# A change to a kernel

A Trainium2 kernel in raw Bass. Each change is traced through the code before it is run; then its result is given, and at the end why.

## The inputs

From the reference program:

~~~python
D_MODEL = 1024
BATCH = 1
SEQ = 1024
DEPTH = 1
DEC_BATCH = 8
DEC_SEQ = 16
PAST_LEN = 512
CHUNK = 64
N_META = 16
EPS = 1e-6
HGRN_HEADS = 4
HGRN_DK = 128
HGRN_DV = 128
HGRN_WIDTH = HGRN_HEADS * HGRN_DK
ATTN_HEADS = 8
KV_HEADS = 2
HEAD_DIM = 64
GQA_GROUP = ATTN_HEADS // KV_HEADS
ATTN_WIDTH = ATTN_HEADS * HEAD_DIM
KV_WIDTH = KV_HEADS * HEAD_DIM
WINDOW = 128
WINDOW_CHUNKS = WINDOW // CHUNK
MIX_WIDTH = HGRN_WIDTH + ATTN_WIDTH
NUM_BUCKETS = 32
MAX_DISTANCE = 128
N_GROUPS = 4
EXPERTS_PER_GROUP = 8
N_EXPERTS = N_GROUPS * EXPERTS_PER_GROUP
TOP_K = 2
D_FF_EXPERT = 512
MOE_BLOCK = 128
SPLITS = (HGRN_WIDTH, 2 * HGRN_WIDTH, 3 * HGRN_WIDTH, 4 * HGRN_WIDTH,
          4 * HGRN_WIDTH + ATTN_WIDTH, 4 * HGRN_WIDTH + ATTN_WIDTH + KV_WIDTH,
          4 * HGRN_WIDTH + ATTN_WIDTH + 2 * KV_WIDTH, 4 * HGRN_WIDTH + ATTN_WIDTH + 2 * KV_WIDTH + D_MODEL)
IN_COLS = 4 * HGRN_WIDTH + ATTN_WIDTH + 2 * KV_WIDTH + 2 * D_MODEL
~~~

The reference program's inputs, by name, type and shape:

~~~text
x_prompt: float32 [1, 1024, 1024]
x_sample: float32 [8, 16, 1024]
cache_swa_k: float32 [1, 8, 128, 2, 64]
cache_swa_v: float32 [1, 8, 128, 2, 64]
state_hgrn: float32 [1, 8, 4, 128, 128]
meta_tokens: float32 [16, 1024]
rel_bias_table: float32 [32, 8]
hgrn_lower_bounds: float32 [2, 512]
w_norm_mix: float32 [1, 1024]
w_in: float32 [1, 1024, 4864]
hgrn_out_norm: float32 [1, 128]
q_norm: float32 [1, 64]
k_norm: float32 [1, 64]
attn_sinks: float32 [1, 8]
w_branch: float32 [1, 1024, 1024]
w_out: float32 [1, 1024, 1024]
w_norm_ffn: float32 [1, 1024]
w_router_group: float32 [1, 1024, 4]
b_router_group: float32 [1, 4]
w_router_expert: float32 [1, 1024, 32]
b_router_expert: float32 [1, 32]
w_expert_gate: float32 [1, 32, 1024, 512]
w_expert_up: float32 [1, 32, 1024, 512]
w_expert_down: float32 [1, 32, 512, 1024]
~~~

## The kernel

This version passes the check below. Parts that the changes do not touch are left out, as marked.

~~~python
from contextlib import ExitStack
import numpy as np
import concourse.bass as bass
from concourse import mybir
F32 = mybir.dt.float32
I32 = mybir.dt.int32
U32 = mybir.dt.uint32
U8 = mybir.dt.uint8
ALU = mybir.AluOpType
ACT = mybir.ActivationFunctionType
AX = mybir.AxisListType.X
ds = bass.ds
P = 128
D = 1024
KC = D // P
SEQ = 1024
PT = SEQ // P
ST = PT
MT = PT + 1
NT = PT + 1
STREAMS, SLEN = 8, 16
META = 16
TOK = SEQ + STREAMS * SLEN + META
H = 4
HW = H * P
AH, KVH, HD = 8, 2, 64
G = AH // KVH
WIN = 128
NE, NG, EPG = 32, 4, 8
# ... lines 30 to 44 left out
UNITS = NE // 4 * 3
# ... lines 46 to 52 left out
def host_constants():
    eye = np.eye(P, dtype=np.float32)
# ... lines 55 to 74 left out
    before = (s < t).astype(np.float32)
    stream_of = (np.arange(P)[:, None] // SLEN == np.arange(STREAMS)[None]).astype(np.float32)
    rows = np.broadcast_to(np.arange(P, dtype=np.float32), (P, P)).copy()
# ... lines 78 to 90 left out
    def sb(self, name, shape, dt=F32):
        return self.ctx.enter_context(self.nc.sbuf_tensor(name, shape, dt))
    def sem(self, name):
        return self.ctx.enter_context(self.nc.semaphore(name))
def project(nc, A, T, ps):
    with ExitStack() as ctx:
# ... lines 97 to 142 left out
        rows = lambda t: META if t == MT else P
        cols = lambda t: (t * P, t * P + rows(t))
# ... lines 145 to 147 left out
        T.used = [s_eye, s_vec, s_keep, s_rstd, s_xs, s_xt, s_xn, s_job, s_exp, s_f, s_kin, s_ln, s_save, s_tb, s_rv, s_vd] + x_in + w_in + s_free
# ... lines 149 to 253 left out
        def _(act):
# ... lines 255 to 279 left out
            for j, (b, kind, a, s) in enumerate(jobs):
# ... lines 281 to 286 left out
                if a == MT and kind in ("hv", "akv"):
                    dst = T.v if kind == "hv" else T.akv
# ... lines 289 to 389 left out
def recur(nc, A, T, ps):
    with ExitStack() as ctx:
# ... lines 392 to 402 left out
        S = m.sb("S", [P, HW])
# ... lines 404 to 425 left out
        s_o = m.sem("r_o")
# ... lines 427 to 439 left out
        sst, qm, vm = by_stream(T.kT), by_stream(T.qT), by_stream(T.bT)
# ... lines 441 to 448 left out
        T.s_states = s_sw
# ... lines 450 to 476 left out
        T.used_r = [s_const, s_eb, s_dl, s_dle, s_qe, s_kc, s_kd, s_kt, s_kdn, s_dd, s_e, s_qk, s_lv, s_m, s_ma, s_o, s_su,
                    s_s, s_sq, s_ss, s_r, s_y, s_yt, s_mx, s_out, s_zw, s_st, s_qm, s_vm, s_so, s_sn, s_sw, s_wgt, s_hg, s_he,
                    s_sg, s_gj, s_ge, s_gs, s_gw, s_aj, s_ac, s_aw] + s_xt
# ... lines 480 to 574 left out
            def tile(i, n):
                if isinstance(i, int) and i == PT - 1:
                    prepare(ST, 0, SLEN)
                else:
                    prepare(i + 1, 1 - n)
                output_gate(i)
# ... lines 581 to 594 left out
        def _(act):
# ... lines 596 to 632 left out
            def queries(i):
                act.wait_ge(s_aj, i + 1)
                if later(i, 1):
                    act.wait_ge(s_aw, 16 * i)
                act.copy(aqs, psa[:, :]).then_inc(s_ac, 1)
# ... lines 638 to 675 left out
            def tile(i, n):
                last = isinstance(i, int) and i == ST
                act.activation(ebl[:, n, :], heads(T.bT[:, i, :])[:, :, P - 1], ACT.Exp)
                for l in range(SLEVELS if last else LEVELS):
                    level(i, l)
                    if l == 0:
                        act.wait_ge(s_kt, i + 2)
                        if later(i, 1):
                            act.wait_ge(s_su, i + 1)
                        act.copy(kdn[:, :], psy[:, :]).then_inc(s_kdn, 1)
                        if later(i, 1):
                            squares(i - 1)
                    if l == 1 and later(i, 1):
                        merge_gate(i - 1, psg)
                    if l == 2 and later(i, 1):
                        scales(i - 1)
                        queries(i - 1)
                    if l == 3 and not last:
                        decays(i + 1, 1 - n)
                    if l == 4 and later(i, 1):
                        mixed(i - 1)
                    if l == 5:
                        output_gate(i)
                if last:
                    mixed(i - 1)
                    act.wait_ge(s_m, i * MD + SLEVELS + 1)
                    diagonal().then_inc(s_ma, 1)
                    queries(i)
                    output_gate(i)
                else:
                    far_levels(i)
# ... lines 707 to 714 left out
        def _(dve):
# ... lines 716 to 764 left out
            def square_sums(i):
                dve.wait_ge(s_sq, i + 1)
                dve.tensor_reduce(ss[:, :], heads(sq[:, :]), AX, ALU.add).then_inc(s_ss, 1)
# ... lines 768 to 786 left out
            def tile(i, n):
                last = isinstance(i, int) and i == ST
                levels = SLEVELS if last else LEVELS
                if last:
                    dve.wait_ge(s_o, PT)
                    dve.memset(near[:, :, :], 0.0)
                    dve.memset(M[:, :], 0.0)
                    dve.drain()
                for l in range(levels):
                    if l + 1 < levels:
                        difference(i, l + 1)
                    operands(i, l)
                    if l == 0 and later(i, 1):
                        dve.wait_ge(s_o, i)
                    if l < MD:
                        near_level(i, l)
                    if l == 1 and later(i, 1):
                        square_sums(i - 1)
                    if l == 2 and later(i, 1):
                        state(i - 1, 1 - n)
                    if l == 3 and later(i, 1):
                        outputs(i - 1)
                if last:
                    near_level(i, levels)
                else:
                    difference(i + 1, 0)
# ... lines 813 to 824 left out
        def _(pe):
# ... lines 826 to 853 left out
            def queries(i, b, k):
                if k == 0:
                    if isinstance(i, int) and i == 0:
                        pe.wait_ge(T.s_waq, 16)
                    if later(i, 1):
                        pe.wait_ge(s_ac, i)
                mm = pe.matmul(psa[:, :], XK(b, k), T.waq[:, k, :], start=(k == 0), stop=(k == KC - 1))
                if k == KC - 1:
                    mm.then_inc(s_aj, 1)
# ... lines 863 to 966 left out
def attend(nc, A, T, ps):
    with ExitStack() as ctx:
        m = Memory(nc, ctx)
        RW = KVH * HD
        SK = WIN + META + SLEN
        far, sink, window, bmeta, qgain, kgain, sfar = T.far, T.sink, T.window, T.bmeta, T.qgain, T.kgain, T.sfar
# ... lines 973 to 980 left out
        kss = m.sb("kss", [P, (MT + 1) * KVH])
        big = m.sb("big", [P, STREAMS * SK])
        kT = m.sb("kTall", [P, TOK])
# ... lines 984 to 990 stand in the diff
        pmT = m.sb("pmT", [P, P])
        one = m.sb("one", [P, KVH])
        mx = m.sb("mx", [P, AH])
        dens = m.sb("dens", [P, 2, AH])
        den = dens[:, 0, :]
        es = m.sb("es", [P, AH])
# ... lines 997 to 1009 left out
        s_p = m.sem("a_p")
# ... lines 1011 to 1014 left out
        s_ma = m.sem("a_ma")
# ... lines 1016 to 1024 stand in the diff
        pairs = lambda ap: ap.rearrange("p (k g) -> p k g", k=KVH)
        ksT = m.sb("ksT", [P, STREAMS, SK])
        wts = big[:, 0:STREAMS * SK].rearrange("p (j n) -> p j n", n=SK)
# ... lines 1028 to 1031 left out
        GJ = 3
        gb = m.sb("gb", [P, GJ, 512])
# ... lines 1034 to 1041 stand in the diff
        s_xt = [m.sem(f"a_xt{n}") for n in range(2)]
        s_gj = m.sem("a_gj")
# ... lines 1044 to 1053 left out
        def _(sp):
            sp.wait_ge(T.s_states, 16 * H)
            with nc.allow_non_contiguous_dma(reason="small tables"):
# ... lines 1057 to 1062 left out
                for cache, out in ((A.cache_swa_k, A.k_sample), (A.cache_swa_v, A.v_sample)):
                    sp.dma_start(out[0, :, 0:WIN - SLEN], cache[0, :, SLEN:WIN]).then_inc(s_out, 16)
                for h in range(AH):
                    rows = slice(h * SLEN, (h + 1) * SLEN)
                    sp.dma_start(sbias[rows, 0:WIN], bass.AP(V.tensor, h * RELS + 127, [[SKEW, SLEN], [1, WIN]])).then_inc(s_sb, 16)
                    sp.dma_start(sbias[rows, WIN + META:SK],
                                 bass.AP(V.tensor, h * RELS + 255, [[SKEW, SLEN], [1, SLEN]])).then_inc(s_sb, 16)
                sp.dma_start(sfar[:, 0:1], bass.AP(V.tensor, 0, [[RELS, AH], [0, SLEN], [1, 1]])).then_inc(s_sb, 16)
# ... lines 1071 to 1077 stand in the diff
                sp.dma_start(T.g_dram[t, :, 0:GJ * 512], gb[:, :, :].rearrange("p j n -> p (j n)")).then_inc(s_gw, 16)
            def load(t, number, buf):
# ... lines 1080 to 1083 left out
            with nc.allow_non_contiguous_dma(reason="small tables"):
                for j in range(STREAMS):
                    sp.dma_start(vmn[META:META + SLEN, j, :],
                                 T.akv[j * SLEN:(j + 1) * SLEN, ST, RW:2 * RW]).then_inc(s_sv, 16)
                    sp.dma_start(vmn[0:META, j, :], T.akv[0:META, MT, RW:2 * RW]).then_inc(s_sv, 16)
                sp.dma_start(A.v_prompt[0, 0].rearrange("w k d -> w (k d)"), T.akv[:, PT - 1, RW:2 * RW]).then_inc(s_out, 16)
                for j in range(STREAMS):
                    sp.dma_start(A.v_sample[0, j, WIN - SLEN:WIN].rearrange("w k d -> w (k d)"),
                                 T.akv[j * SLEN:(j + 1) * SLEN, ST, RW:2 * RW]).then_inc(s_out, 16)
                sp.wait_ge(s_k, 4)
                sp.dma_start(A.k_prompt[0, 0].rearrange("w k d -> w (k d)"), T.akv[:, PT - 1, 0:RW]).then_inc(s_out, 16)
                for j in range(STREAMS):
                    sp.dma_start(A.k_sample[0, j, WIN - SLEN:WIN].rearrange("w k d -> w (k d)"),
                                 T.akv[j * SLEN:(j + 1) * SLEN, ST, 0:RW]).then_inc(s_out, 16)
# ... lines 1098 to 1108 left out
            sp.wait_ge(s_o, PT)
# ... lines 1110 to 1113 left out
        def _(pool):
            w_in = A.w_in[0].rearrange("(k p) n -> p k n", p=P)
            pool.dma_start(wg[2][:, :, :], w_in[:, :, C_GA + 512:C_GA + D]).then_inc(s_wg[2], 16)
            pool.memset(one[:, :], 1.0)
            pool.memset(vm[:, :], 0.0).then_inc(s_z, 1)
            pool.drain()
# ... lines 1120 to 1129 stand in the diff
                                       one[:, :].unsqueeze(2).to_broadcast([P, KVH, META]), ALU.mult).then_inc(s_pm, 1)
            meta(0, first=True)
# ... lines 1132 to 1138 stand in the diff
        @block.scalar
        def _(act):
# ... lines 1141 to 1143 left out
            act.activation(qn[0:META, 0:RW], keys[0:META, MT, :], ACT.Square).then_inc(s_k, 1)
# ... lines 1145 to 1148 left out
            def norm(i):
# ... lines 1150 to 1152 left out
                act.activation(qss[:, :], qss[:, :], ACT.Exp, scale=-0.5).then_inc(s_ql, 1)
            def gate(number, j, bank):
                if j == 0 and (not isinstance(number, int) or number):
                    act.wait_ge(s_gw, 16 * number)
                act.wait_ge(s_gj, GJ * number + j + 1)
                act.activation(gb[:, j, :], ps[2 + bank][:, :], ACT.Exp, scale=-1.0).then_inc(s_ge, 1)
                act.drain()
                act.activation(gb[:, j, :], gb[:, j, :], ACT.Ln, bias=1.0)
                act.drain()
                act.activation(gb[:, j, :], gb[:, j, :], ACT.Exp, scale=-1.0).then_inc(s_gs, 1)
            def operands(i, n, reused=True):
                if reused:
                    act.wait_ge(s_s, (i - 1) * G)
# ... lines 1166 to 1172 left out
            def sample_operands():
                act.wait_ge(s_s, (PT - 1) * G)
                act.wait_ge(s_qt, ST + 1)
                act.copy(qs[:, ST % 2, :].rearrange("p (j g s) -> p g j s", g=G, s=SLEN),
# ... lines 1177 to 1184 stand in the diff
                    for k in range(KVH):
# ... lines 1186 to 1213 stand in the diff
            square(0)
            act.activation(kss[:, 0:NT * KVH], kss[:, 0:NT * KVH], ACT.Ln, scale=1.0 / HD, bias=T.eps[:, :])
            act.activation(kss[0:META, NT * KVH:], kss[0:META, NT * KVH:], ACT.Ln, scale=1.0 / HD, bias=T.eps[0:META, :])
            act.drain()
            act.activation(kss[:, 0:NT * KVH], kss[:, 0:NT * KVH], ACT.Exp, scale=-0.5)
            act.activation(kss[0:META, NT * KVH:], kss[0:META, NT * KVH:], ACT.Exp, scale=-0.5).then_inc(s_k, 1)
# ... lines 1220 to 1222 left out
            for n in range(3):
                act.wait_ge(s_ktp, n + 1)
                w = 512 if n < 2 else P + META
                act.copy(kT[:, 512 * n:512 * n + w], ps[(0, 1, 6)[n]][:, 0:w]).then_inc(s_kte, 1)
            act.drain()
            for n in range(2):
                act.copy(kw[:, n, 0:META], kT[:, SEQ + P:TOK])
            for n in range(2):
                act.wait_ge(s_sk, n + 1)
# ... lines 1232 to 1237 stand in the diff
                tile(2 * i - 1, 1)
                tile(2 * i, 0)
# ... lines 1240 to 1248 left out
            for n in range(2):
                act.copy(ptc[:, 4 * n:4 * n + 4, :], ps[4 + n][:, :].rearrange("p (j n) -> p j n", n=P))
# ... lines 1251 to 1260 stand in the diff
            dve.wait_ge(s_k, 1)
            dve.tensor_reduce(kss[:, 0:NT * KVH], sqk, AX, ALU.add)
            dve.tensor_reduce(kss[0:META, NT * KVH:], qn[0:META, 0:RW].rearrange("p (k n) -> p k n", n=HD), AX, ALU.add)
            dve.drain().then_inc(s_k, 1)
            dve.wait_ge(s_qq, 1)
            dve.tensor_reduce(qss[:, :], qsq.rearrange("p (h n) -> p h n", n=HD), AX, ALU.add).then_inc(s_qr, 1)
# ... lines 1267 to 1284 left out
            def square_sums(i):
                dve.wait_ge(s_qq, i + 1)
                dve.tensor_reduce(qss[:, :], qsq.rearrange("p (h n) -> p h n", n=HD), AX, ALU.add).then_inc(s_qr, 1)
            def queries(i):
                q = T.aq[:, i, :].rearrange("p (k g n) -> p k g n", k=KVH, n=HD)
                qq = qn[:, :].rearrange("p (g k n) -> p k g n", k=KVH, n=HD)
                if not isinstance(i, int) or i:
                    dve.wait_ge(s_qt, i)
                dve.wait_ge(s_ql, i + 1)
                dve.tensor_tensor(qq, q, pairs(qss[:, :]).unsqueeze(3).to_broadcast([P, KVH, G, HD]), ALU.mult)
                dve.drain()
                qh = qn[:, :].rearrange("p (h n) -> p h n", n=HD)
                dve.tensor_tensor(qh, qh, qgain[:, :].unsqueeze(1).to_broadcast([P, AH, HD]), ALU.mult)
                dve.drain().then_inc(s_qn, 1)
            def softmax(i, g, first=False):
                dve.wait_ge(s_s, i * G + g + 1)
                if g >= 2 or not first:
                    dve.wait_ge(s_pt, i * G + g - 1)
                    dve.wait_ge(s_pm, i * G + g - 1)
                for k in range(KVH):
                    h, raw, out = k * G + g, ps[k], sc[:, g % 2, k, :]
                    if first:
                        dve.tensor_tensor(out[:, 0:META], raw[:, 0:META], bmeta[:, h, :], ALU.add)
                        dve.memset(out[:, META:META + P], NEG)
                        dve.tensor_tensor(out[:, META + P:], raw[:, META + P:KEYS], bias[:, h, META + P:], ALU.add)
                    else:
                        dve.tensor_tensor(out, raw[:, 0:KEYS], bias[:, h, :], ALU.add)
                dve.drain()
                mg = pairs(mx[:, :])[:, :, g]
                dve.tensor_reduce(mg, sc[:, g % 2, :, :], AX, ALU.max)
                dve.drain()
# ... lines 1316 to 1346 stand in the diff
                              window[:, :].unsqueeze(1).to_broadcast([P, AH, 2 * P]), ALU.add)
# ... lines 1348 to 1358 stand in the diff
            dve.wait_ge(s_ss, 1)
            for n in range(3):
                js = slice(3 * n, min(3 * n + 3, STREAMS))
                w = js.stop - js.start
                dve.tensor_tensor(wts[:, js, :], ps[4 + n][:, 0:w * SK].rearrange("p (j n) -> p j n", n=SK),
                                  sbias[:, :].unsqueeze(1).to_broadcast([P, w, SK]), ALU.add)
            dve.drain()
            dve.tensor_reduce(mx[:, :], wts, AX, ALU.max)
            dve.drain()
            dve.tensor_scalar(mx[:, :], mx[:, :], sfar[:, 1:2], -1.0, ALU.max, ALU.mult).then_inc(s_ss, 1)
# ... lines 1369 to 1385 left out
            dve.tensor_tensor(T.mg[:, 0:512], T.gt[:, 0, 0, 0, :], T.gt[:, 0, 0, 1, :], ALU.add).then_inc(T.s_mg, 1)
            dve.wait_ge(s_ss, 8)
            for n in range(2):
                for k in range(KVH):
                    rows = slice(64 * k, 64 * k + 64)
                    src = ps[4 + n][rows, :].rearrange("p (j n) -> p j n", n=P)[:, :, 64 * k:64 * k + 64]
                    for c in range(2):
                        dve.tensor_tensor(on2[rows, 4 * n:4 * n + 4, 64 * c:64 * c + 64], src,
                                          den[rows, 4 * n:4 * n + 4].unsqueeze(2).to_broadcast([64, 4, 64]), ALU.mult)
# ... lines 1395 to 1404 stand in the diff
            def scores(i, g, n):
                if g or not isinstance(i, int) or i:
                    pe.wait_ge(s_m, i * G + g)
                if g == 0:
                    pe.wait_ge(s_qs, i + 1)
                for k in range(KVH):
                    rows = slice(64 * k, 64 * k + 64)
# ... lines 1412 to 1414 left out
            def gate(number, n, j, k):
                if k == 0:
                    if j == 0 and (not isinstance(number, int) or number):
                        pe.wait_ge(s_xt[n], 8 * (number - n) + 16 * n)
                    if j >= 2 or not isinstance(number, int) or number:
                        pe.wait_ge(s_ge, GJ * number + j - 1)
                own = isinstance(number, int) and number == 0
                x = xst[:, k // 4, k % 4 * P:(k % 4 + 1) * P] if own else xt[:, n, k * P:(k + 1) * P]
                mm = pe.matmul(ps[2 + (n + j) % 2][:, :], x, wg[j][:, k, :],
                               start=(k == 0), stop=(k == KC - 1))
                if k == KC - 1:
                    mm.then_inc(s_gj, 1)
# ... lines 1427 to 1433 stand in the diff
                        w = sc[:, g % 2, k, :]
                        pe.transpose(ps[4 + k][:, P:2 * P], w[:, META:META + P], T.eye[:, :])
                        last = pe.transpose(ps[4 + k][:, 2 * P:3 * P], w[:, META + P:], T.eye[:, :])
                    last.then_inc(s_pt, 1)
                    if g + 1 < G:
                        scores(i, g + 1, n)
# ... lines 1440 to 1446 stand in the diff
                        if g == G - 1 and f == FILL // 2 - 1:
                            pe.wait_ge(s_pm, i * G + G)
                            pe.wait_ge(s_pa, i * G + G)
                            if not first:
# ... lines 1451 to 1475 stand in the diff
                    gate(0, 0, j, k)
            first_gate(0)
# ... lines 1478 to 1484 left out
            pe.wait_ge(s_sc, 16)
            for j in range(STREAMS):
# ... lines 1487 to 1493 stand in the diff
            first_gate(2)
            tile(0, 0, first=True)
            with pe.Fori(1, PT // 2) as i:
                tile(2 * i - 1, 1)
# ... lines 1498 to 1505 stand in the diff
                    last = pe.matmul(ps[2 * c + g][:, :], T.mixT[:, 0, kk * P:(kk + 1) * P], (T.wb, T.wb1)[c][:, kk, :],
                                     start=(k == 0), stop=(k == H - 1))
                return last
            for j in range(STREAMS):
                for k in range(KVH):
                    rows = slice(64 * k, 64 * k + 64)
                    last = pe.matmul(ps[4 + j // 3][rows, (j % 3) * SK:(j % 3 + 1) * SK],
# ... lines 1513 to 1519 stand in the diff
            for j in range(STREAMS):
                last = pe.transpose(ps[4 + j // 4][:, (j % 4) * P:(j % 4 + 1) * P], wts[:, j, 0:WIN], T.eye[:, :])
            last.then_inc(s_ss, 1)
            pe.wait_ge(s_mo, PT)
            for j in range(STREAMS):
                last = pe.transpose(ps[6 + j // 4][0:META + SLEN, (j % 4) * P:(j % 4 + 1) * P],
# ... lines 1526 to 1532 stand in the diff
            for j in range(STREAMS):
                o = ps[4 + j // 4][:, (j % 4) * P:(j % 4 + 1) * P]
                pe.matmul(o, ptc[:, j, :], cv[:, j, :], start=True, stop=False)
# ... lines 1536 to 1542 stand in the diff
def merge(nc, A, T, ps):
    with ExitStack() as ctx:
        m = Memory(nc, ctx)
        at = lambda name, shape, offset, dt=F32: nc.alloc_sbuf_tensor_at(name, shape, dt, offset=offset)
        wb = [T.wb, T.wb1]
# ... lines 1548 to 1550 left out
        mg = T.mg
# ... lines 1552 to 1581 left out
        vm = tiny("o_vm", [P, 8])
# ... lines 1583 to 1630 left out
        def _(sp):
# ... lines 1632 to 1642 left out
            for s in range(STEPS):
                if here(s + 1):
                    gates(s + 1)
                if here(s - 2):
                    sp.wait_ge(s_h, s - 1)
                    dst = A.y_sample.rearrange("b s d -> (b s) d") if s - 2 == ST else A.y_prompt[0, (s - 2) * P:(s - 1) * P, :]
# ... lines 1649 to 1740 left out
        def _(dve):
# ... lines 1742 to 1750 left out
            def half(t, c):
                n = t % 2
                cols = slice(c * 512, c * 512 + 512)
# ... lines 1754 to 1770 left out
            def rows(t):
# ... lines 1772 to 1822 left out
            def residual(t):
                dve.wait_ge(s_po, t + 1)
                dve.wait_ge(s_hr[t % RING], 16 * (t // RING + 1))
                for c in range(2):
                    cols = slice(c * 512, c * 512 + 512)
# ... lines 1828 to 1914 left out
def experts(nc, A, T, ps):
    with ExitStack() as ctx:
# ... lines 1917 to 1953 left out
        shared = lambda g: unit_experts(3 * g)[1]
        @block.sync
        def _(sp):
            def gate(dst, e, sem):
                sp.dma_start(dst[:, :, :], A.w_expert_gate[0, e].rearrange("(p k) f -> p k f", k=KC)).then_inc(sem, 16)
            def up(dst, e, sem):
# ... lines 1960 to 1966 stand in the diff
                if u + 2 < UNITS:
                    sp.wait_ge(s_g, u + 1)
# ... lines 1969 to 2002 left out
        def _(act):
# ... lines 2004 to 2011 left out
            for u in range(UNITS + 1):
                if here(u):
# ... lines 2014 to 2018 left out
                    act.activation(act_[:, :], act_[:, :], ACT.Ln, bias=1.0)
# ... lines 2020 to 2026 stand in the diff
                    act.wait_ge(s_hp, u)
                    if u >= 2:
                        act.wait_ge(s_d, u - 1)
                    act.copy(hT[:, :], ps[6][:, :]).then_inc(s_hc, 1)
                    if j == 2 and u + 1 < UNITS:
                        act.wait_ge(s_u, u + 1)
                        act.dma_start(T.fu[:, :, :], A.w_expert_up[0, shared(g + 1)].rearrange("(p k) f -> p k f", k=KC)).then_inc(T.s_fu, 16)
                    if j == 0 and u < UNITS:
                        act.wait_ge(s_d, u)
                        act.dma_start(T.fd[:, :, :], A.w_expert_down[0, shared(g)].rearrange("(p k) f -> p k f", k=FF // P)).then_inc(T.s_fd, 16)
# ... lines 2037 to 2100 left out
        def _(pe):
# ... lines 2102 to 2114 left out
            for u in range(UNITS + 1):
# ... lines 2116 to 2142 left out
                if here(u - 1):
# ... lines 2144 to 2149 left out
                    for c in range(2):
                        cols = slice(c * 512, c * 512 + 512)
# ... lines 2152 to 2309 left out
        T = Names()
        ps = [ctx.enter_context(nc.psum_tensor(f"ps{i}", [P, 512], F32)) for i in range(8)]
        m = Memory(nc, ctx)
        T.eye = m.sb("eye", [P, P])
        T.eps = m.sb("eps", [P, 1])
        T.s_const = m.sem("s_const")
        T.s_whg = m.sem("whg_in")
        T.s_waq = m.sem("waq_in")
        T.s_aq0 = m.sem("aq0_in")
        T.s_aq = m.sem("aq_in")
        T.wnT = m.sb("wnT", [P, KC])
        T.ones, T.cum = m.sb("ones", [P, P]), m.sb("cum", [P, NE])
        T.slots, T.idx = m.sb("slots", [P, UNITS, 2]), m.sb("idx", [P, UNITS], I32)
        T.n_over, T.over_e, T.over_q = m.sb("n_over", [P, 1], I32), m.sb("over_e", [P, OVER], I32), m.sb("over_q", [P, OVER], I32)
        T.spare = m.sb("spare", [P, 36])
        internal = lambda name, shape: nc.dram_tensor(name, shape, F32, kind="Internal").ap()
        T.xn_dram = internal("xn_dram", [NT, P, D])
        T.g_dram = internal("g_dram", [NT, P, 2 * D])
        T.aq_dram = internal("aq_dram", [NT, P, AH * HD])
        T.x_dram = internal("x_dram", [NT * P, D])
        T.tab = internal("tab", [NT * P * NE, 2])
        at = lambda name, shape, offset, dt=F32: nc.alloc_sbuf_tensor_at(name, shape, dt, offset=offset)
        w_shape, d_shape = [P, KC, FF], [P, FF // P, D]
        T.eg = [at("eg0", w_shape, 149984), at("eg1", w_shape, 18400)]
        T.eu = [at("eu0", w_shape, 166368), at("eu1", w_shape, 34784)]
        T.ed = [at("ed0", d_shape, 117216), at("ed1", d_shape, 51168)]
        T.fg = [at("fg0", w_shape, 84448), at("fg1", w_shape, 133600)]
        T.fu, T.fd = at("fu", w_shape, 100832), at("fd", d_shape, 182752)
        T.s_eg, T.s_eu, T.s_ed = ([m.sem(f"e_{w}{n}") for n in range(2)] for w in ("wg", "wu", "wd"))
        T.s_fg = [m.sem(f"e_fg{n}") for n in range(2)]
        T.s_fu, T.s_fd = m.sem("e_fu"), m.sem("e_fd")
        T.s_slots = m.sem("e_slots")
        T.s_xs = [m.sem(f"e_xs{n}") for n in range(2)]
        T.s_add = m.sem("e_add")
        T.xs = at("xs", [P, 2, D], 199136)
        T.s_wg0 = m.sem("a_wg0")
        T.wg0 = at("wg0", [P, KC, 512], 84448)
        T.wg1 = at("wg1", [P, KC, 512], 212960)
        T.s_wg1 = m.sem("a_wg1")
        T.kgain, T.qgain = at("kgain", [P, HD], 141888), at("qgain", [P, HD], 142144)
        T.sink, T.sfar, T.far = at("sink", [P, AH], 142400), at("sfar", [P, 2], 142432), at("far", [P, AH], 142464)
        T.bmeta, T.window = at("bmeta", [P, AH, META], 142496), at("window", [P, 2 * P], 162368)
        T.s_tab = m.sem("a_tab")
        T.wb1, T.s_wb1 = at("wb1", [P, KC, 512], 84448), m.sem("wb1_in")
        T.wo = [at("wo0", [P, KC, 512], 182752), at("wo1", [P, KC, 512], 212960)]
        T.s_wo = [m.sem(f"m_wo{c}") for c in range(2)]
        T.gt, T.mg = at("gt", [P, 2, 2, 2, 512], 55776), at("mg", [P, D], 199136)
        T.s_gt0, T.s_pb, T.s_mg = m.sem("m_gt0"), m.sem("m_pb"), m.sem("m_mg")
        T.relv_dram = internal("relv_dram", (1, AH * RELS))
        T.V = internal("relv_rows", (P, AH * RELS))
        wide = m.sb("wide", [P, KC * TOK])
        T.xnT = wide[:, :].rearrange("p (k n) -> p k n", k=KC)
        T.mixT = wide[:, 0:NT * 2 * HW].rearrange("p (t n) -> p t n", t=NT)
        with ExitStack() as mix:
            m = Memory(nc, mix)
            T.akv = m.sb("akv", [P, MT + 1, 4 * HD])
# ... lines 2366 to 2381 left out
            T.wb = m.sb("wb", [P, KC, 512])
# ... lines 2383 to 2400 left out
    A = Names()
    A.x_prompt = given("x_prompt")
    A.x_sample = given("x_sample")
    A.cache_swa_k = given("cache_swa_k")
    A.cache_swa_v = given("cache_swa_v")
    A.state_hgrn = given("state_hgrn")
    A.meta_tokens = given("meta_tokens")
    A.rel_bias_table = given("rel_bias_table")
    A.hgrn_lower_bounds = given("hgrn_lower_bounds")
    A.w_norm_mix = given("w_norm_mix")
    A.w_in = given("w_in")
    A.hgrn_out_norm = given("hgrn_out_norm")
    A.q_norm = given("q_norm")
    A.k_norm = given("k_norm")
    A.attn_sinks = given("attn_sinks")
    A.w_branch = given("w_branch")
    A.w_out = given("w_out")
    A.w_norm_ffn = given("w_norm_ffn")
    A.w_router_group = given("w_router_group")
    A.b_router_group = given("b_router_group")
    A.w_router_expert = given("w_router_expert")
    A.b_router_expert = given("b_router_expert")
    A.w_expert_gate = given("w_expert_gate")
    A.w_expert_up = given("w_expert_up")
    A.w_expert_down = given("w_expert_down")
    A.c_eye = given("c_eye")
    A.c_masks = given("c_masks")
    A.c_keep = given("c_keep")
    A.c_bucket = given("c_bucket")
    A.c_window = given("c_window")
    A.c_before = given("c_before")
    A.c_stream = given("c_stream")
    A.c_rows = given("c_rows")
    A.c_tokens = given("c_tokens")
    A.c_group = given("c_group")
    A.c_tab = given("c_tab")
    A.y_prompt = returned("y_prompt")
    A.y_sample = returned("y_sample")
    A.k_prompt = returned("k_prompt")
    A.v_prompt = returned("v_prompt")
    A.s_prompt = returned("s_prompt")
    A.k_sample = returned("k_sample")
# ... lines 2443 to 2447 left out
~~~

## The check

Each version is built for the chip and then run in the instruction-level simulator with its race detector on. The run must end, and the outputs must be finite and agree with the reference within bounds. A version can fail by a data race, a semaphore race, a deadlock, NaN or inf, wrong values, a read of memory that it has not written, or a refusal by the build. The simulator fills memory that was never written with NaN and refuses most reads of bytes that still belong to an earlier tile.

## Change 1, to the kernel above

~~~diff
--- before.py
+++ after.py
@@ -984,7 +984,7 @@
         kw = m.sb("kw", [P, 2, KEYS])
         qs = m.sb("qs", [P, 2, AH * HD])
         qss = m.sb("qss", [P, AH])
-        pt = m.sb("pt", [P, KVH, 2 * P])
+        vm = m.sb("vm", [P, AH * HD])
         m.sb("past_window", [P, 320])
         sc = m.sb("sc", [P, 2, KVH, KEYS])
         pm = m.sb("pm", [P, KVH, G, META])
@@ -1016,9 +1016,9 @@
         s_z = m.sem("a_z")
         s_vm = m.sem("a_vm")
         s_o = m.sem("a_o")
-        s_es = m.sem("a_es")
+        s_nr = m.sem("a_nr")
+        s_vw = m.sem("a_vw")
         s_on = m.sem("a_on")
-        s_ot = m.sem("a_ot")
         s_mo = m.sem("a_mo")
         s_out = m.sem("a_out")
         keys = T.akv[:, :, 0:RW]
@@ -1034,8 +1034,8 @@
         m.sb("past_wg2", [P, 4720])
         wg = [T.wg0, T.wg1, nc.alloc_sbuf_tensor_at("wg2", [P, KC, 512], F32, offset=182752)]
         xt = m.sb("xt", [P, 2, D])
-        vm = m.sb("vm", [P, AH * HD])
-        on = m.sb("on", [P, AH * HD])
+        pt = m.sb("pt", [P, KVH, 2, 2, P])
+        vw = m.sb("vw", [P, 2, RW])
         xst = T.mixT[:, 0:2, HW:]
         qsq = big[:, 0:AH * HD]
         s_wg = [T.s_wg0, T.s_wg1, m.sem("a_wg2")]
@@ -1071,7 +1071,8 @@
                 sp.wait_ge(s_z, 1)
                 for h in range(AH):
                     k = h // G
-                    sp.dma_start(vm[h * META:(h + 1) * META, h * HD:(h + 1) * HD],
+                    c = h % G * P + k * HD
+                    sp.dma_start(vm[h * META:(h + 1) * META, c:c + HD],
                                  T.akv[0:META, MT, RW + k * HD:RW + (k + 1) * HD]).then_inc(s_vm, 16)
             def store(t, number):
                 sp.wait_ge(s_gs, GJ * number + GJ)
@@ -1120,10 +1121,16 @@
             pool.wait_ge(s_b, 16)
             for sem in T.used_r:
                 pool.sem_clear(sem)
-            pool.dma_start(T.wb[:, :, :], A.w_branch[0].rearrange("(k p) n -> p k n", p=P)[:, :, 0:512]).then_inc(T.s_wb, 16)
+            def branch_weights(dst, cols, sem):
+                pool.dma_start(dst[:, 0:H, :], A.w_branch[0, 0:HW].rearrange("(k p) n -> p k n", p=P)[:, :, cols]).then_inc(sem, 16)
+                for k in range(KVH):
+                    first = HW + k * G * HD
+                    pool.dma_start(dst[64 * k:64 * k + 64, H:, :],
+                                   A.w_branch[0, first:first + G * HD].rearrange("(g d) n -> d g n", d=HD)[:, :, cols]).then_inc(sem, 16)
+            branch_weights(T.wb, slice(0, 512), T.s_wb)
             def meta(i, first=False):
                 for g in range(G):
-                    pool.wait_ge(s_p, i * G + g + 1)
+                    pool.wait_ge(s_nr, i * G + g + 1)
                     if g == 0 and not first:
                         pool.wait_ge(s_mt, i)
                     pool.tensor_tensor(pm[:, :, g, :], sc[:, g % 2, :, 0:META],
@@ -1132,7 +1139,7 @@
             with pool.Fori(1, PT) as i:
                 meta(i)
             pool.wait_ge(s_gj, GJ * PT + 1)
-            pool.dma_start(T.wb1[:, :, :], A.w_branch[0].rearrange("(k p) n -> p k n", p=P)[:, :, 512:]).then_inc(T.s_wb1, 16)
+            branch_weights(T.wb1, slice(512, D), T.s_wb1)
             for n, c in enumerate((1, 0)):
                 pool.wait_ge(s_gj, GJ * PT + 2 + n)
                 pool.dma_start(T.wo[c][:, :, :], A.w_out[0].rearrange("(k p) n -> p k n", p=P)[:, :, c * 512:c * 512 + 512]).then_inc(T.s_wo[c], 16)
@@ -1177,8 +1184,8 @@
                          ps[7][:, :].rearrange("p (g j s) -> p g j s", g=G, s=SLEN))
                 act.drain().then_inc(s_qs, 1)
             def finish(i):
-                act.wait_ge(s_ot, i + 1)
-                act.copy(T.mixT[:, i, HW:], ps[7][:, :]).then_inc(s_mo, 1)
+                act.wait_ge(s_o, i + 1)
+                act.copy(T.mixT[:, i, HW:], ps[6][:, :]).then_inc(s_mo, 1)
             def tile(i, n, first=False, last=False):
                 for g in range(G):
                     act.wait_ge(s_m, i * G + g + 1)
@@ -1186,28 +1193,31 @@
                         h = k * G + g
                         act.activation(sc[:, g % 2, k, :], sc[:, g % 2, k, :], ACT.Exp, bias=mx[:, h:h + 1],
                                        accum_out=dens[:, n, h:h + 1])
+                    eg = pairs(es[:, :])[:, :, g]
+                    act.activation(eg, eg, ACT.Exp)
                     act.drain().then_inc(s_p, 1)
                     if g == 1:
                         norm(i + 1)
+                    elif g == 3:
+                        gate(i + 1, 1, n)
                     act.wait_ge(s_pt, i * G + g + 1)
                     for k in range(KVH):
-                        act.copy(pt[:, k, :], ps[4 + k][:, P:3 * P])
+                        act.copy(pt[:, k, :, g % 2, :], ps[4 + k][:, P:3 * P].rearrange("p (b q) -> p b q", q=P))
                     act.drain().then_inc(s_pa, 1)
                     if g == 0:
+                        if not first:
+                            finish(i - 1)
+                            act.copy(vw[:, n, :], T.akv[:, i, RW:2 * RW]).then_inc(s_vw, 1)
                         square(i + 1)
                         gate(i, 2, n)
                     elif g == 1:
-                        if not first:
-                            finish(i - 1)
                         gate(i + 1, 0, 1 - n)
                     elif g == 2:
                         if last:
                             sample_operands()
                         else:
                             operands(i + 1, 1 - n, not first)
-                        gate(i + 1, 1, n)
                     else:
-                        act.activation(es[:, :], es[:, :], ACT.Exp).then_inc(s_es, 1)
                         act.wait_ge(s_mt, i + 1)
                         act.copy(pmT[:, :], ps[4][:, 0:P]).then_inc(s_ma, 1)
             act.wait_ge(s_k, 2)
@@ -1232,6 +1242,7 @@
                 act.copy(ksT[:, 4 * n:4 * n + 4, 0:WIN], ps[4 + n][:, :].rearrange("p (j n) -> p j n", n=P))
             act.copy(ksT[:, :, WIN:WIN + META], kT[:, SEQ + P:TOK].unsqueeze(1).to_broadcast([P, STREAMS, META]))
             act.copy(ksT[:, :, WIN + META:], kT[:, SEQ:SEQ + P].rearrange("p (j s) -> p j s", s=SLEN)).then_inc(s_sk, 1)
+            act.copy(vw[:, 0, :], T.akv[:, 0, RW:2 * RW])
             operands(0, 0, reused=False)
             tile(0, 0, first=True)
             with act.Fori(1, PT // 2) as i:
@@ -1251,10 +1262,10 @@
             act.drain().then_inc(s_ss, 1)
             act.wait_ge(s_ss, 9)
             for n in range(2):
-                for odd in range(2):
-                    rows = slice(64 * odd, 64 * odd + 64)
-                    act.copy(T.mixT[rows, ST, HW:].rearrange("p (c j s) -> p c j s", c=4, s=SLEN)[:, :, 4 * n:4 * n + 4, :],
-                             ps[6 + n][rows, :].rearrange("p (j c o s) -> p o c j s", j=4, c=4, o=2)[:, odd])
+                for k in range(KVH):
+                    rows = slice(64 * k, 64 * k + 64)
+                    act.copy(T.mixT[rows, ST, HW:].rearrange("p (g j s) -> p g j s", g=G, s=SLEN)[:, :, 4 * n:4 * n + 4, :],
+                             ps[6 + n][rows, :].rearrange("p (j k g s) -> p k g j s", j=4, k=KVH, g=G)[:, k])
         @block.vector
         def _(dve):
             sqk = big[:, 0:NT * RW].rearrange("p (t k n) -> p (t k) n", k=KVH, n=HD)
@@ -1316,31 +1327,28 @@
                 dve.tensor_tensor(mg, mg, pairs(sink[:, :])[:, :, g], ALU.max)
                 dve.drain()
                 dve.tensor_scalar(mg, mg, -1.0, None, ALU.mult)
-                if g == G - 1:
-                    dve.drain()
-                    dve.tensor_tensor(es[:, :], sink[:, :], mx[:, :], ALU.add)
+                dve.drain()
+                dve.tensor_tensor(pairs(es[:, :])[:, :, g], pairs(sink[:, :])[:, :, g], mg, ALU.add)
                 dve.drain().then_inc(s_m, 1)
-            def finish(i, n, first=False):
-                d = dens[:, n, :]
-                dve.wait_ge(s_es, i + 1)
-                dve.tensor_tensor(d, d, es[:, :], ALU.add)
+            def normalize(i, g, n):
+                d = pairs(dens[:, n, :])[:, :, g]
+                dve.wait_ge(s_p, i * G + g + 1)
+                dve.tensor_tensor(d, d, pairs(es[:, :])[:, :, g], ALU.add)
                 dve.drain()
                 dve.reciprocal(d, d)
                 dve.drain()
-                dve.wait_ge(s_o, i + 1)
-                if not first:
-                    dve.wait_ge(s_ot, i)
-                dve.tensor_tensor(on[:, :].rearrange("p (h n) -> p h n", n=HD), ps[6][:, :].rearrange("p (h n) -> p h n", n=HD),
-                                  d.unsqueeze(2).to_broadcast([P, AH, HD]), ALU.mult).then_inc(s_on, 1)
-            def tile(i, n, first=False, second=False):
-                softmax(i, 0, first)
-                if not first:
-                    finish(i - 1, 1 - n, second)
-                softmax(i, 1, first)
-                square_sums(i + 1)
-                softmax(i, 2, first)
-                queries(i + 1)
-                softmax(i, 3, first)
+                for k in range(KVH):
+                    w = sc[:, g % 2, k, :]
+                    dve.tensor_scalar(w, w, dens[:, n, k * G + g:k * G + g + 1], None, ALU.mult)
+                dve.drain().then_inc(s_nr, 1)
+            def tile(i, n, first=False):
+                for g in range(G):
+                    softmax(i, g, first)
+                    if g == 1:
+                        square_sums(i + 1)
+                    elif g == 2:
+                        queries(i + 1)
+                    normalize(i, g, n)
             queries(0)
             dve.wait_ge(s_b, 16)
             dve.tensor_tensor(bias[:, :, META:], bias[:, :, META:],
@@ -1348,11 +1356,10 @@
             dve.tensor_copy(bias[:, :, 0:META], far[:, :].unsqueeze(2).to_broadcast([P, AH, META]))
             dve.drain()
             tile(0, 0, first=True)
-            tile(1, 1, second=True)
+            tile(1, 1)
             with dve.Fori(1, PT // 2) as i:
                 tile(2 * i, 0)
                 tile(2 * i + 1, 1)
-            finish(PT - 1, 1)
             dve.wait_ge(s_sb, 16 * (2 * AH + 1))
             dve.tensor_copy(sbias[:, WIN:WIN + META], sfar[:, 0:1].to_broadcast([P, META]))
             dve.drain()
@@ -1395,10 +1402,8 @@
             dve.drain().then_inc(s_on, 1)
         @block.tensor
         def _(pe):
-            def queries(i, reused=True):
+            def queries(i):
                 pe.wait_ge(s_qn, i + 1)
-                if reused:
-                    pe.wait_ge(s_mo, i - 1)
                 for g in range(G):
                     last = pe.transpose(ps[7][:, g * P:(g + 1) * P], qn[:, g * P:(g + 1) * P], T.eye[:, :])
                 last.then_inc(s_qt, 1)
@@ -1427,7 +1432,7 @@
             FILL = GJ * KC // G
             def tile(i, n, first=False, last_=False):
                 for g in range(G):
-                    pe.wait_ge(s_p, i * G + g + 1)
+                    pe.wait_ge(s_nr, i * G + g + 1)
                     if g or not first:
                         pe.wait_ge(s_pa, i * G + g)
                     for k in range(KVH):
@@ -1440,7 +1445,7 @@
                     elif not last_:
                         scores(i + 1, 0, 1 - n)
                     if g == 2:
-                        queries(i + 1, not first)
+                        queries(i + 1)
                     for f in range(FILL):
                         j, k = divmod(g * FILL + f, KC)
                         gate(i + 1, 1 - n, j, k)
@@ -1451,25 +1456,22 @@
                                 pe.wait_ge(s_ma, i)
                             pe.transpose(ps[4][:, 0:P], pm[:, :, :, :].rearrange("p k g m -> p (k g m)"),
                                          T.eye[:, :]).then_inc(s_mt, 1)
-                    if g == 0 and not first:
-                        pe.wait_ge(s_on, i)
-                        normalized()
+                    if g % 2 == 0:
+                        continue
+                    if g == 1 and not first:
+                        pe.wait_ge(s_vw, i)
                     pe.wait_ge(s_pa, i * G + g + 1)
-                    for k in range(KVH):
-                        h = k * G + g
-                        o = ps[6][:, h * HD:(h + 1) * HD]
-                        c = slice(RW + k * HD, RW + (k + 1) * HD)
-                        if not first:
-                            pe.matmul(o, pt[:, k, 0:P], T.akv[:, i - 1, c], start=(h == 0), stop=False)
-                        pe.matmul(o, pt[:, k, P:], T.akv[:, i, c], start=(first and h == 0), stop=False)
+                    two = slice(2 * P * (g // 2), 2 * P * (g // 2 + 1))
+                    for b in range(1 if first else 0, 2):
+                        for k in range(KVH):
+                            pe.matmul(ps[6][64 * k:64 * k + 64, two], vw[:, n if b else 1 - n, k * HD:(k + 1) * HD],
+                                      pt[:, k, b, :, :], start=(g == 1 and (first or b == 0)), stop=False)
                 pe.wait_ge(s_ma, i + 1)
                 if first:
                     pe.wait_ge(s_vm, 16 * AH)
-                pe.matmul(ps[6][:, :], pmT[:, :], vm[:, :], start=False, stop=True).then_inc(s_o, 1)
-            def normalized():
-                for c in range(4):
-                    last = pe.transpose(ps[7][:, c * P:(c + 1) * P], on[:, c * P:(c + 1) * P], T.eye[:, :])
-                last.then_inc(s_ot, 1)
+                for c in range(G):
+                    last = pe.matmul(ps[6][:, c * P:(c + 1) * P], vm[:, c * P:(c + 1) * P], pmT[:, :], start=False, stop=(c == G - 1))
+                last.then_inc(s_o, 1)
             def first_gate(j):
                 pe.wait_ge(s_wg[j], 16)
                 for k in range(KC):
@@ -1487,7 +1489,7 @@
                 last = pe.transpose(ps[4 + j // 4][:, (j % 4) * P:(j % 4 + 1) * P], ck[:, j, :], T.eye[:, :])
                 if j % 4 == 3:
                     last.then_inc(s_sk, 1)
-            queries(0, reused=False)
+            queries(0)
             pe.wait_ge(s_kte, 3)
             pe.wait_ge(s_sk, 3)
             scores(0, 0, 0)
@@ -1498,8 +1500,6 @@
                 tile(2 * i, 0)
             tile(PT - 1, 1, last_=True)
             pe.wait_ge(s_qs, ST + 1)
-            pe.wait_ge(s_on, PT)
-            normalized()
             def branch(c, g):
                 for k in range(H):
                     kk = g * H + k
@@ -1513,7 +1513,7 @@
                                      qs[rows, ST % 2, j * G * SLEN:(j + 1) * G * SLEN],
                                      ksT[rows, j, :], start=True, stop=True)
             last.then_inc(s_ss, 1)
-            pe.wait_ge(T.s_wb, 16)
+            pe.wait_ge(T.s_wb, 48)
             branch(0, 0)
             branch(0, 1).then_inc(T.s_pb, 1)
             pe.wait_ge(s_ss, 3)
@@ -1526,7 +1526,7 @@
                                     wts[:, j, WIN:SK], T.eye[:, :])
             last.then_inc(s_ss, 1)
             pe.wait_ge(s_ge, GJ * NT)
-            pe.wait_ge(T.s_wb1, 16)
+            pe.wait_ge(T.s_wb1, 48)
             branch(1, 0)
             pe.wait_ge(s_ss, 7)
             pe.wait_ge(s_sv, 16 * 2 * STREAMS + 16)
@@ -1536,7 +1536,7 @@
                 last = pe.matmul(o, ptm[:, j, :], vmn[:, j, :], start=False, stop=True)
             last.then_inc(s_ss, 1)
             branch(1, 1).then_inc(T.s_pb, 1)
-            pe.wait_ge(s_on, PT + 1)
+            pe.wait_ge(s_on, 1)
             for j in range(STREAMS):
                 last = pe.transpose(ps[6 + j // 4][:, (j % 4) * P:(j % 4 + 1) * P], on2[:, j, :], T.eye[:, :])
             last.then_inc(s_ss, 1)
@@ -1960,7 +1960,6 @@
                 sp.dma_start(dst[:, :, :], A.w_expert_up[0, e].rearrange("(p k) f -> p k f", k=KC)).then_inc(sem, 16)
             def down(dst, e, sem):
                 sp.dma_start(dst[:, :, :], A.w_expert_down[0, e].rearrange("(p k) f -> p k f", k=FF // P)).then_inc(sem, 16)
-            gate(T.fg[1], shared(1), T.s_fg[1])
             sp.dma_start(ids[:, :], A.c_rows).then_inc(s_ids, 16)
             for u in range(UNITS):
                 g, j, n = u // 3, u % 3, u % 2
@@ -2020,7 +2019,7 @@
                     act.drain()
                     act.activation(act_[:, :], act_[:, :], ACT.Exp, scale=-1.0).then_inc(s_sg, 1)
                 g, j = u // 3, u % 3
-                if j == 1 and g >= 1 and 3 * g + 3 < UNITS:
+                if j == 1 and 3 * g + 3 < UNITS:
                     e = shared(g + 1)
                     act.dma_start(T.fg[(g + 1) % 2][:, :, :], A.w_expert_gate[0, e].rearrange("(p k) f -> p k f", k=KC)).then_inc(T.s_fg[(g + 1) % 2], 16)
                 if here(u - 1):
~~~

### Trace

1. The diff, in order.
- `vm` takes the old `pt` slot (512 floats for 512). `pt` becomes `[P, KVH, 2, 2, P]` (1024 floats) in place of `vm` and `on`. `vw` (256 floats) is new.
- Semaphores `s_es` and `s_ot` go; `s_nr` and `s_vw` come.
- SP: `vm` columns become `c = h % G * P + k * HD`.
- Pool: `branch_weights` issues three DMAs per half. `meta` waits on `s_nr`.
- ACT: `finish` reads `ps[6]` after `s_o`. `es` is exponentiated per g, `pt` is written by g parity, `vw` is copied, and gate 1 moves to g 3. The sample `mixT` copy changes layout.
- DVE: `normalize` replaces `finish`.
- PE: `queries` loses `s_mo`, the value matmuls are paired and transposed, and `normalized()` goes with its `s_on` waits. Weight waits become 48, and the last `s_on` wait becomes 1.
- Experts: the SP load of `fg[1]` moves to ACT at u = 1.

2. Does the value layout agree with the weights? The output `ps[6][64 * k:64 * k + 64, two]` has (k, d) on partitions, and columns g*128+q. For g = 1 `two` is 0:256; for g = 3 it is 256:512. The `pt[:, k, b, :, :]` operand gives 2 x 128 = 256 columns, g parity outermost. `branch_weights` puts row 512 + k*256 + g*64 + d at partition 64k + d, chunk H + g. For `vm`, head h = k*G+g has rows h*16 and columns g*128 + k*64, and `pmT` rows are (k g m). All agree. The sample copy picks `(j k g s)` at k from partitions 64k, which is the same layout.

3. Are the accumulation bits right? For tile 0 only b = 1 runs, with `start` at g = 1 for both k; the two halves touch different quadrants. For a later tile, b = 0 starts in both halves and b = 1 adds. At g = 3 there is no start, but the earlier start cleared the whole bank on those quadrants, so columns 256:512 are overwritten first and then added to. The Trainium skill's PSUM page gives exactly that zero region. `vm` with `start=False` then adds on set bits. This closes.

4. Can the new chain of waits stall? Tile i, g = 0: `softmax` raises `s_m` to 4i+1, ACT raises `s_p`, `normalize` raises `s_nr`, PE transposes and raises `s_pt`. `scores(i, 1)` needs only `s_m` 4i+1. ACT then waits for `s_o` i, raised at the end of PE tile i-1, and `square(i + 1)` feeds DVE `square_sums(i + 1)` at g = 1. ACT's `norm(i + 1)` at g = 1 comes after its `s_p`, and DVE's `square_sums` precedes its `normalize`, so neither holds the other. `queries(i + 1)` at g = 2 waits for `s_ql` from that `norm`.
   The moved gate needs `s_gj` 3(i+1)+2. FILL = 6, so j = 1, k = 7 is issued in g = 2. PE's next demand on it is `s_ge` 3(i+2)-1 in tile i+1, g = 0. No cycle.

5. Buffers in the loop. `pt` parity 0 is rewritten after `s_pt` of g = 2, which PE raises after the g = 1 value matmuls; the skill says matmuls complete in program order. `vw[:, n]` is rewritten after `s_o` i, past every reader in tile i-1, and read after `s_vw` i; tile 0's copy is covered by ACT's drain before `s_pa`. `es` and `dens` columns pass DVE, ACT, DVE through `s_m` and `s_p`. `ps[7]` is now only the query bank: `queries(i + 2)` follows `s_nr` of tile i+1, which follows ACT's drains after `operands(i + 1)`.
   For `ps[6]` within the loop, PE's g = 1 waits `s_vw` i and `s_pa` 4i+2, both after ACT's `finish(i - 1)` with a drain between. Ordered.

6. Other counts. `T.s_wb` 48 is three DMAs of 16. `s_on` now has one increment shown, at the sample's end, and the wait is 1. `fg[1]` still gets one load for group 1, at u = 1 where j = 1 and g = 0. The space added is 1 KiB; the start of `xt` is not printed, so the total cannot be formed. Whether bytes under the new `vm` are still being stored by the previous phase when Pool clears them also depends on unprinted offsets.

7. What went with the removed `pe.wait_ge(s_on, PT)` and `normalized()` after the last tile? Before, `s_on` = 8 meant DVE had finished reading `ps[6]` of tile 7. Now the reader of `ps[6]` is ACT: `act.wait_ge(s_o, i + 1)`, then `act.copy(T.mixT[:, i, HW:], ps[6][:, :]).then_inc(s_mo, 1)`. Calls from tiles 1 to 7 cover i-1 = 0 to 6, so `s_mo` is 7. `pe.wait_ge(s_mo, PT)` needs 8, so `finish(7)` runs after the loop, on an unprinted line, and cannot start before PE's final `s_o` reaches 8.

8. What does PE do after raising `s_o` to 8? It runs `pe.wait_ge(s_qs, ST + 1)`, met by `sample_operands` in tile 7, g = 2, before the last value matmuls. Then it runs the stream loop: `ps[4 + j // 3][rows, ...]`. For j = 0 to 2 the bank is 4, for j = 3 to 5 it is 5, for j = 6 and 7 it is 6, with `start=True`. So j = 6 writes `ps[6]` columns 0:SK, SK = 160, over both row halves.
   Does any wait lie between? The printed lines from `tile(PT - 1, 1, last_=True)` to that matmul hold only the `s_qs` wait and the body of `branch`, a definition. `pe.wait_ge(s_mo, PT)` stands later, before the `ps[6 + j // 4]` transposes. Nothing makes j = 6 follow ACT's copy of tile 7. Twelve small matmuls separate the two, which is no ordering.

9. Ranking. The loop is sound in values, counts and waits. The fault is at the seam: PE overwrites bank 6 while ACT's `finish(7)` reads it, same bank and quadrants, unordered on every schedule. A race detector is expected to report it before any value is compared. The forecast is a data race on PSUM bank 6.

Verdict before the run: it fails with a data race (chance of passing: 5 in 100).

### Result

The version failed with a data race.

~~~text
PsumBankConflict: PSUM bank conflict (core 0): PE WRITE(ps6) and the earlier Activation READ(ps6) both use PSUM bank 6, partitions 0-31, and nothing orders them: the earlier instruction is Activation instruction #849 and engine PE is only synchronized with Activation instructions through #845.
Prior Instruction I-4471 : ACT TensorCopy wait:S[a_o]>=8 out=[dt.float32@wide_set+7680:[[9344, 128], [1, 512]]] in=[dt.float32@ps6_set:[[512, 128], [1, 512]]]  update:S[a_mo]++1
Current Instruction I-5481 :  PE Matmult out=[dt.float32@ps6_set:[[512, 64], [1, 160]]] in=[dt.float32@ksT_set+960:[[1280, 64], [1, 160]], dt.float32@qs_set+384:[[1024, 64], [1, 64]]] start_tensor_calc=True stop_tensor_calc=True tile_size=(64, 64) tile_position=(0, 0) 
~~~

## Trying a fix

Steps 7 and 8 found it. The message's Activation #849, the `a_o`>=8 copy that raises `a_mo`, is `finish(7)`; the PE matmul writing `ps6` columns 0:160 is j = 6. PE knows Activation only through #845. `pe.wait_ge(s_mo, PT)` must precede the score loop.

~~~diff
--- before.py
+++ after.py
@@ -1501,4 +1501,5 @@
             tile(PT - 1, 1, last_=True)
             pe.wait_ge(s_qs, ST + 1)
+            pe.wait_ge(s_mo, PT)
             def branch(c, g):
                 for k in range(H):
~~~

`s_mo` reaches 8 only when the copy of tile 7 out of bank 6 completes, so j = 6 and j = 7 now follow it. That copy needs `s_o` 8, raised before the new wait. A deadlock would need an unprinted Activation wait on later PE work ahead of `finish(7)`, which is unlikely. The sample phase after this point, the new weight layout and buffers at unprinted offsets have not yet been proven by a run, so a hidden fault is the main risk. Chance of passing: 83 in 100.

The patched version passed the check.

The pass confirms that waiting for the eighth `s_mo` removes the conflict without a deadlock; the patched version was not run on a chip. It cures the fault with more order than needed: "must precede the score loop" is too strong, since j = 0 to 5 write banks 4 and 5. Their overlap with the copy is given up, and the later `pe.wait_ge(s_mo, PT)` is now redundant. The forecast's deadlock risk was a guess at left-out lines.

## Why change 1 failed

Before the change DVE was the last reader of bank 6, and `pe.wait_ge(s_on, PT)` held PE until it had finished. The rule is the one on the Trainium skill's PSUM page: a PE write that overlaps an ACT read in one bank and quadrant raises an error and mostly corrupts the read, so a run on a chip could give wrong data (not run).

The trace in hindsight. The forecast was right. Steps 7 and 8 decided it, and both hold. Step 5 is wrong in one detail: it puts a drain between `finish(i - 1)` and both of PE's waits, while `s_vw` is raised by the very next `act.copy` with no drain before it. The drains that raise `s_p` and `s_pa` at g = 1 order bank 6 there, the first by way of `s_nr`. Step 7 inferred the final `finish(7)` from left-out lines and the later `s_mo` wait; the message confirms it, since its output lies in tile 7's slot. Step 6 left the space total and the new bytes of `vm` open; the patched version keeps both and passes, which settles them as far as the check goes. That pass likewise supports steps 2 to 5 on layout, accumulation, waits and loop buffers.

To carry over. When a change moves the last read of a PSUM bank to another engine and deletes the old reader's semaphore wait, look past the loop for the next access by a different engine to the same bank and quadrant, such as a matmul, and name the wait that orders it after the new reader.
